# A change to a kernel

A Trainium2 kernel in raw Bass. Each change is traced through the code before it is run; then its result is given, and at the end why.

## The inputs

From the reference program:

~~~python
D_MODEL = 1024
BATCH = 1
SEQ = 256
DEPTH = 2
DEC_BATCH = 8
DEC_SEQ = 1
PAST_LEN = 2048
PAGE_SIZE = 128
F32 = jnp.float32
EPS = 1e-6
CHUNK = 128
N_EVEN = (DEPTH + 1) // 2
N_ODD = DEPTH // 2
D_FF = 2816
SSD_D_INNER = 2 * D_MODEL
SSD_HEAD_DIM = 64
SSD_HEADS = SSD_D_INNER // SSD_HEAD_DIM
SSD_GROUPS = 4
SSD_D_STATE = 128
SSD_CONV = 4
SSD_CONV_CH = SSD_D_INNER + 2 * SSD_GROUPS * SSD_D_STATE
RET_HEADS = 4
RET_QK = D_MODEL
RET_V = 2 * D_MODEL
RET_DK = RET_QK // RET_HEADS
RET_DV = RET_V // RET_HEADS
ROPE_BASE = 10000.0
AB_SIZES = (SSD_D_INNER, SSD_CONV_CH, SSD_HEADS, RET_QK, RET_QK, RET_V, RET_V)
IN_AB = sum(AB_SIZES)
M_HEADS = 4
M_QK = D_MODEL // 2
M_V = D_MODEL
M_DK = M_QK // M_HEADS
M_DV = M_V // M_HEADS
C_SIZES = (M_QK, M_QK, M_V, M_HEADS, M_HEADS, M_V)
IN_C = sum(C_SIZES)
MEM_LEN = 256
X_HEADS = 4
X_HEAD_DIM = D_MODEL // X_HEADS
kernel_name = 'hybrid_ssd_retention_mlstm_macaron_step'
~~~

The reference program's inputs, by name, type and shape:

~~~text
x_prompt: float32 [1, 256, 1024]
x_sample: float32 [8, 1, 1024]
cache_mem_k: float32 [2, 8, 256, 4, 256]
cache_mem_v: float32 [2, 8, 256, 4, 256]
state_conv: float32 [1, 8, 3, 3072]
state_ssm: float32 [1, 8, 32, 64, 128]
state_ret: float32 [1, 8, 4, 256, 512]
state_mlstm_c: float32 [1, 8, 4, 128, 256]
state_mlstm_n: float32 [1, 8, 4, 128]
state_mlstm_m: float32 [1, 8, 4]
mem_prompt: float32 [1, 256, 1024]
norm_ffn1: float32 [2, 1024]
w_ffn1_in: float32 [2, 1024, 5632]
w_ffn1_out: float32 [2, 2816, 1024]
norm_mix: float32 [2, 1024]
w_in_ab: float32 [1, 1024, 11296]
ssd_conv_w: float32 [1, 4, 3072]
ssd_conv_b: float32 [1, 3072]
ssd_dt_bias: float32 [1, 32]
ssd_a_log: float32 [1, 32]
ssd_d: float32 [1, 32]
ssd_norm: float32 [1, 2048]
w_out_ab: float32 [1, 4096, 1024]
w_in_c: float32 [1, 1024, 3080]
mlstm_i_bias: float32 [1, 4]
mlstm_f_bias: float32 [1, 4]
mlstm_norm: float32 [1, 1024]
w_out_c: float32 [1, 1024, 1024]
norm_xattn: float32 [2, 1024]
norm_mem: float32 [2, 1024]
w_xq: float32 [2, 1024, 1024]
w_xkv: float32 [2, 1024, 2048]
w_xo: float32 [2, 1024, 1024]
norm_ffn2: float32 [2, 1024]
w_ffn2_in: float32 [2, 1024, 5632]
w_ffn2_out: float32 [2, 2816, 1024]
norm_final: float32 [1024]
~~~

## The kernel

This version passes the check below. Parts that the changes do not touch are left out, as marked.

~~~python
from contextlib import ExitStack
import numpy as np
import concourse.bass as bass
from concourse import mybir
F32 = mybir.dt.float32
F32R = mybir.dt.float32r
ALU = mybir.AluOpType
ACT = mybir.ActivationFunctionType
AX = mybir.AxisListType.X
P = 128
D = 1024
KD = D // P
NP = 256
NS = 8
T = NP + NS
FF = 2816
KF = FF // P
EPS = 1e-6
# ... lines 19 to 21 left out
CT = CONV_CH // P
RH, RDK, RDV = 4, 256, 512
MH, MDK, MDV = 4, 128, 256
XH, XD, MEM = 4, 256, 256
SLOTS = 4
CHUNK = 2048
LEAD = 2
def build(nc, A, O):
    with ExitStack() as ctx:
        sem_of = lambda name: ctx.enter_context(nc.semaphore(name))
        base = (nc.sbuf_base + 63) // 64 * 64
        top = [base]
        def place(name, shape, dt=F32, at=None):
            n = int(np.prod(shape[1:])) * 4
            if at is None:
                at = top[0]
                top[0] += (n + 31) // 32 * 32
# ... lines 39 to 45 left out
        ident = place("ident", [P, P])
        ones = place("ones", [P, P])
        g1 = place("g1", [P, 112])
        g2 = place("g2", [P, 120])
        tab_at = top[0]
        rot = place("rot", [P, 4, T])
        rstd4 = place("rstd4", [P, 4, T], at=tab_at)
        dtab_at = top[0]
        dtab = place("dtab", [P, RH, NP])
        tail = place("tail", [P, 2 * RH])
        cols = place("cols", [P, 64])
        dcol = cols[:, 0:16]
        sel = place("sel", [40, NS], F32R)
# ... lines 59 to 64 stand in the diff
        sg = place("sg", [P, 2, T])
        ht = place("ht", [P, 2, T])
        acc = place("acc", [P, 2, T], at=gate_at)
        rstd1 = place("rstd1", [P, 1, T])
        REG = top[0]
        psum = ctx.enter_context(nc.psum_tensor("psum", [P, 8, 512], F32))
# ... lines 71 to 78 left out
        gate_ready = sem_of("gate_ready")
# ... lines 80 to 82 left out
        ms_done = sem_of("ms_done")
        sd_done = sem_of("sd_done")
        rstd_done = sem_of("rstd_done")
# ... lines 86 to 104 left out
        tot = dict(nx=0, xq=0, xacc=0, chunk=0, use=0, ffn=0, gate=0, stores=0, sq=0, grp=0, app=0, xt=0, tp=0)
        def link(eng, which, ins):
            count[which] += 1
            ins.then_inc(order[which], 1)
            eng.wait_ge(order[which], count[which])
# ... lines 110 to 112 left out
        stages = []
        class Stage:
            def sp(S, e): pass
            def pe(S, e): pass
            def act(S, e): pass
            def dve(S, e): pass
            def pool(S, e): pass
# ... lines 120 to 131 left out
        def behind(make):
# ... lines 133 to 139 left out
        class Linear(Stage):
            def __init__(S, W, n, kt, tiles, parts, rhs, ready=None, act=None, dve=None, cpu=1, cols=T, turned=False, per=0, kwise=None, pool=None, hooks=None, early=False, ahead=None, straight=False, mid=None):
# ... lines 142 to 158 left out
            def sp(S, e):
                def load(i, r):
                    slot = (S.c0 + r) % SLOTS
                    e.wait_ge(chunk_done, i * 4 + (S.c0 + r + 1))
                    for dst, src in S.parts(raw[:, slot, :], i, r):
                        e.dma_start(dst, src).then_inc(landed[slot], 16)
                walk(e, S.n, load)
            def split_hi(S, e, i, r):
# ... lines 167 to 169 left out
                nc.scalar.activation(whi[:, c % SLOTS, 0:m], raw[:, c % SLOTS, 0:m], ACT.Copy).then_inc(hi_done, 1)
            def split_lo(S, e, i, r):
# ... lines 172 to 174 left out
                nc.vector.tensor_tensor(wlo[:, c % SLOTS, 0:m], raw[:, c % SLOTS, 0:m], whi[:, c % SLOTS, 0:m].bitcast(F32),
                                        ALU.subtract).then_inc(lo_done, 1)
# ... lines 177 to 246 left out
            def hook(S, which, e, i, l, hooks=None):
# ... lines 248 to 250 left out
            def act(S, e):
                S.both(e, Linear.split_hi, S.eact, "act")
# ... lines 253 to 258 left out
            def dve(S, e):
                S.base = count["lin"]
                S.both(e, Linear.split_lo, S.edve, "dve")
                count["lin"] = S.base + S.per * (S.n // S.cpu)
            def chain(S, e, l):
                n = [0]
                def go(ins):
                    n[0] += 1
                    assert n[0] <= S.per
                    ins.then_inc(order["lin"], 1)
# ... lines 269 to 294 left out
        def residual(W, n, kt, tiles, parts, rhs, scale, gcol, ready=None, cpu=1, hooks=None, by_token=False, kwise=None):
# ... lines 296 to 328 left out
            def pool(S, e):
                e.wait_ge(bank_free, u0 + 2)
                e.memset(acc[:, :, :], 0.0).then_inc(acc_done, 1)
                def add(i, r):
# ... lines 333 to 347 left out
            def dve(e, l, par, use):
                e.tensor_scalar(dst[:, bass.ds(l * 2, 2), :], psum[:, 2 * par:2 * par + 2, 0:n], scale, None,
                                ALU.mult).then_inc(bank_free, 1)
# ... lines 351 to 353 left out
            def dve(e, l, par, use):
                e.scalar_tensor_tensor(out=dst[:, bass.ds(l * 2, 2), :], in0=psum[:, 2 * par:2 * par + 2, 0:T], scalar=scale, in1=rstd_two,
                                       op0=ALU.mult, op1=ALU.mult).then_inc(bank_free, 1)
            return dve
        class Stat(Stage):
            def __init__(S, src, groups, g, out, wait=None, n=T):
# ... lines 360 to 364 left out
            def act(S, e):
                for t in range(S.groups * S.g):
# ... lines 367 to 371 left out
                    if t % S.g == S.g - 1:
                        G = t // S.g
                        e.wait_ge(ms_done, S.g0 + G + 1)
                        nc.scalar.activation(S.out[:, G, 0:S.n], ms[:, 0:S.n], ACT.Sqrt).then_inc(sd_done, 1)
            def pe(S, e):
                for t in range(S.groups * S.g):
                    G = S.g0 + t // S.g
# ... lines 379 to 393 left out
        class Apply(Stage):
            def __init__(S, src, groups, g, rs, gcol, hi, lo, n=T, wait=None, out=None):
# ... lines 396 to 401 left out
            def scale(S, e, t):
                G = t // S.g
# ... lines 404 to 417 left out
            def dve(S, e):
# ... lines 419 to 421 left out
                for t in range(S.tiles):
                    ins = S.scale(e, t)
# ... lines 424 to 440 left out
        class XStat(Stage):
            def __init__(S):
                S.n, S.acc = tot["nx"], tot["xacc"]
                stages.append(S)
            def pe(S, e):
                e.wait_ge(acc_done, S.acc)
                e.matmul(psum[:, 5, 0:T], ones[:, :], acc[:, 0, :], start=True, stop=False)
                e.matmul(psum[:, 5, 0:T], ones[:, :], acc[:, 1, :], start=False, stop=True).then_inc(xss_done, 1)
# ... lines 449 to 454 left out
            def act(S, e):
                e.wait_ge(xms_done, S.n)
                nc.scalar.activation(rstd1[:, 0, :], rstd1[:, 0, :], ACT.Sqrt).then_inc(xsd_done, 1)
        class SplitX(Stage):
            def __init__(S, gcol, wait):
                S.gcol, S.wait, S.a0 = gcol, wait, tot["app"]
                tot["app"] += KD
                stages.append(S)
            def act(S, e):
                S.wait(e)
                for t in range(KD):
                    nc.scalar.activation(xnh[:, t, :], x[:, t, :], ACT.Copy, scale=g1[:, S.gcol + t:S.gcol + t + 1]).then_inc(xh_done, 1)
# ... lines 467 to 472 left out
        def after_norm(W, n, parts, stat=None, ahead=None, **kw):
            split = tot["app"] - KD
            ahead = dict(ahead or {})
            ahead[0] = behind(stat or XStat) + ahead.get(0, [])
            return Linear(W, n, KD, 2, parts, (xnh, xnl), kwise=split, ahead=ahead, **kw)
        class Turn(Stage):
            def __init__(S, items, ready=None, act_ready=None, dve_ready=None):
                S.items, S.ready, S.ar, S.dr = items, ready, act_ready, dve_ready
                S.n0 = tot["tp"]
                tot["tp"] += len(items)
                stages.append(S)
# ... lines 484 to 503 left out
            def act(S, e): S.run(e, 0)
            def dve(S, e): S.run(e, 1)
# ... lines 506 to 557 left out
        Turn(items, ready=lambda e: (e.wait_ge(x_in, 32), e.wait_ge(ident_in, 16)))
        x_ready = turned()
        class FirstSplit(Stage):
            def act(S, e):
                for r in range(LEAD):
                    linears[0].split_hi(e, 0, r)
            def dve(S, e):
                for r in range(LEAD):
                    linears[0].split_lo(e, 0, r)
# ... lines 567 to 569 left out
            def dve(S, e):
                e.wait_ge(consts, CONSTS)
                e.tensor_tensor(sel[:, :], ident[0:40, 0:NS], ident[0:40, 32:40], ALU.add).then_inc(sel_done, 1)
            def pe(S, e):
                e.wait_ge(sel_done, 1)
# ... lines 575 to 579 left out
        Turn(items, ready=lambda e: (e.wait_ge(p_in, 80), e.wait_ge(gains_in, 80)))
# ... lines 581 to 585 left out
        rows_turned, rows_hi, rows_lo = sem_of("rows_turned"), sem_of("rows_hi"), sem_of("rows_lo")
        tot["rows"] = 0
        class Rows40(Stage):
            def __init__(S, src, dst, tiles, bank0, ready):
                S.src, S.dst, S.n, S.bank0, S.ready = src, dst, tiles // 4, bank0, ready
                S.r0 = tot["rows"]
                tot["rows"] += S.n
# ... lines 593 to 602 left out
            def act(S, e):
                for j in range(S.n):
                    e.wait_ge(rows_turned, S.r0 + j + 1)
                    nc.scalar.activation(S.dst[0:40, j * 512:(j + 1) * 512], psum[0:40, S.bank0 + j % 2, :], ACT.Copy).then_inc(rows_hi, 1)
# ... lines 607 to 616 left out
        def ffn(layer, w_in, w_out, gcol, stat=None):
# ... lines 618 to 620 left out
            def act(e, l, par, use):
                e.wait_ge(gate_scaled, l + (q0 + 1))
                nc.scalar.activation(sg[:, par, :], sg[:, par, :], ACT.Silu).then_inc(gate_ready, 1)
# ... lines 624 to 637 left out
                def dve(S, e):
                    for q, n in kept:
                        e.wait_ge(q, n)
# ... lines 641 to 643 left out
                def pe(S, e):
                    e.wait_ge(h_ready, f0 + KF + 2)
            residual(w_out, 2 * KD, KF // 2, 1, by_rows(w_out, KF // 2), (Hh, Hl), 0.5, gcol,
                     ready=at_least(h_ready, f0 + KF // 2 + 2), cpu=2, hooks={0: [HReady()]}, by_token=True)
        G_FFN1, G_MIX, G_X, G_MEM, G_FFN2, G_FIN, G_SSD, G_M = 0, 16, 32, 48, 64, 80, 88, 104
# ... lines 649 to 652 left out
            def act(e, l, par, use):
                e.wait_ge(gate_scaled, l + (q0 + 1))
                b = (sg, ht)[par]
                nc.scalar.activation(b[:, :, :], b[:, :, :], func).then_inc(gate_ready, 1)
# ... lines 657 to 668 left out
        def all_of(*ws):
            return lambda e: [w(e) for w in ws] and None
        def at_least(s, n):
            return lambda e: e.wait_ge(s, n)
        SB = 5
# ... lines 674 to 678 left out
        def mixer_ab():
            W = A["w_in_ab"][0]
            R0, R1 = REG, REG + CT * T * 4
# ... lines 682 to 685 left out
            vf = place("vf", [P, 16, T], at=R1 + 16 * T * 4)
# ... lines 687 to 727 left out
            def conv_act(e, l, par, use):
# ... lines 729 to 731 left out
                for q in range(2):
                    ins = nc.scalar.activation(xbc[:, 2 * l + q:2 * l + q + 1, :], u[:, q:q + 1, :], ACT.Identity,
# ... lines 734 to 758 left out
                def dve(S, e):
                    e.wait_ge(consts, CONSTS)
                    link(e, "dve", e.tensor_tensor(rot[:, :, :], rot[:, :, :], rstd1[:, :, :].to_broadcast([P, 4, T]), ALU.mult))
# ... lines 762 to 793 left out
            ut_turn = behind(lambda: Turn([([(utail[:, t, :], P, 11, (t - t0) * P) for t in range(t0, t0 + 4)],
                   lambda e, bank, par, t0=t0: mv(e, par, ctok[:, t0 * P:(t0 + 4) * P], bank[0:11, :])) for t0 in range(0, CT, 4)],
                 ready=at_least(conv_own, 12)))
# ... lines 797 to 804 left out
                def pool(S, e):
                    ct_ready(e)
                    store(e, "pool", O[4].rearrange("l o j c -> (l o j) c"), ctok[0:3, :])
                    store(e, "pool", O[5][0, :, 2, :], ctok[3:11, :])
# ... lines 809 to 879 left out
            class SSDStart(Stage):
# ... lines 881 to 899 left out
                def act(S, e):
                    e.wait_ge(dte_done, 1)
                    nc.scalar.activation(dtE[:, :, :], psum[:, 7, 0:256].rearrange("p (j q) -> p j q", j=16), ACT.Copy).then_inc(dte_ready, 1)
            class SSDState(Stage):
                def __init__(S, j4):
                    S.j4 = j4
# ... lines 906 to 916 left out
                def act(S, e):
# ... lines 918 to 920 left out
                    nc.scalar.activation(hst[:, :, :], psum[:, 4 + S.j4 % 2, :].rearrange("p (j n) -> p j n", j=4), ACT.Copy).then_inc(st_out, 1)
# ... lines 922 to 945 left out
                def pe(S, e):
                    ssd_sums(e, 0)
            class SSDHeads(Stage):
                def __init__(S, s):
                    S.s = s
# ... lines 951 to 964 left out
                def gaps(S, e, h):
# ... lines 966 to 970 left out
                    for b in range(2):
                        ins = e.tensor_scalar(eb[:, h % 2, 2 * b * P:(2 * b + 1) * P], ps[:, b * P:(b + 1) * P],
                                              scT[:, b, h:h + 1], 0.0, ALU.subtract, ALU.max)
                    ins.then_inc(e_diag, 1)
# ... lines 975 to 1005 left out
            def ssd_out_pair(e, j):
# ... lines 1007 to 1010 left out
                e.scalar_tensor_tensor(out=v, in0=v, scalar=dcol[:, j:j + 1], in1=psum[:, 6 + j % 2, 0:NP], op0=ALU.mult,
                                       op1=ALU.add).then_inc(y_out_, 1)
# ... lines 1013 to 1020 left out
                def dve(S, e):
                    for j in (14, 15):
                        ssd_out_pair(e, j)
# ... lines 1024 to 1029 left out
            qs = place("qs", [P, 8, NS], at=R2 + 37376)
            gs = place("gs", [P, 16, NS], at=R2 + 37760)
            ks = place("ks", [P, 8, NS], at=R2 + 38784)
            qks = place("qks", [P, 8, NS], at=R2 + 39040)
            qkb = place("qkb", [P, RH, NS], at=R2 + 39296)
            k_tm = place("k_tm", [P, 2, 1024], at=R0 + 16 * T * 4)
# ... lines 1036 to 1039 left out
            bc_rows = Rows40(xbc[:, 16:24, :], BC.rearrange("p q n -> p (q n)"), 8, 4, all_of(qkv_out, at_least(y_out_, 16)))
            bc_rows_ready = tot["rows"]
            items = []
            for t in range(0, 16, 2):
                items.append(([(vf[:, t + q // 2, (q % 2) * P:(q % 2 + 1) * P], P, P, (q % 2) * 256 + (q // 2) * P) for q in range(4)],
                              lambda e, bank, par, t=t: mv(e, par, v_tm[:, :, t * P:(t + 2) * P], bank.rearrange("p (b n) -> p b n", b=2))))
            for h in range(4):
                def ev(e, bank, par, h=h):
                    for b in range(2):
                        ins = mv(e, par, k_tm[:, b, h * 256:(h + 1) * 256], bank[:, b * 256:(b + 1) * 256], scale=tail[:, 2 * h + b:2 * h + b + 1])
                    return ins
                items.append(([(kf[:, 2 * h + q // 2, (q % 2) * P:(q % 2 + 1) * P], P, P, (q % 2) * 256 + (q // 2) * P) for q in range(4)], ev))
            v_turn = behind(lambda: Turn(items[0:4], ready=all_of(qkv_out, at_least(y_out_, 16))))
            v_turn2 = behind(lambda: Turn(items[4:8]))
            k_turn = behind(lambda: Turn(items[8:12]))
            vt_ready = turned()
            hb_in = [sem_of(f"hb_in{i}") for i in range(4)]
            hb_out = [sem_of(f"hb_out{i}") for i in range(4)]
# ... lines 1058 to 1060 left out
            hy_done = sem_of("hy_done")
            ssd_out = sem_of("ssd_out")
            qk_made = sem_of("ret_qk_made")
            st_view = lambda t, u: t[0, u // 2].rearrange("(j two) d n -> (two d) j n", two=2)[:, 8 * (u % 2):8 * (u % 2) + 8, :]
            class SampleStart(Stage):
                def dve(S, e):
                    e.wait_ge(dte_ready, 1)
                    link(e, "dve", e.tensor_tensor(xdt[:, :, :], xbc[:, 0:16, NP:T], dtE[:, :, 0:NS], ALU.mult))
                    e.tensor_copy(qs[:, :, :], qf[:, :, NP:T])
                    e.tensor_copy(ks[:, :, :], kf[:, :, NP:T])
                    e.tensor_tensor(qks[:, :, :], qf[:, :, NP:T], kf[:, :, NP:T], ALU.mult).then_inc(qk_made, 1)
            class SSDSample(Stage):
                def __init__(S, u):
                    S.u = u
                def load(S, e, u):
                    e.dma_start(hb[:, u % 4, :, :], st_view(A["state_ssm"], u)).then_inc(hb_in[u % 4], 16)
                def pool(S, e):
                    u = S.u
                    if u == 0:
# ... lines 1080 to 1103 stand in the diff
                def pe(S, e):
                    u = S.u
                    if u == 0:
                        e.wait_ge(rows_lo, bc_rows_ready)
                    if u >= 2:
                        e.wait_ge(hy_done, 8 * (u - 1))
# ... lines 1110 to 1116 stand in the diff
                        v, n = hb[:, u % 4, j, :], (j // 4) * P
                        ins = e.scalar_tensor_tensor(out=v, in0=psum[:, 4 + u % 2, n:n + P], scalar=xdt[:, 8 * (u % 2) + j, b:b + 1],
                                                     in1=v, op0=ALU.mult, op1=ALU.add)
                    ins.then_inc(h_new, 1)
                    e.wait_ge(h_new, u + 1)
                    for j in range(8):
                        n, c = 8 * u + j, 256 + (j // 4) * P
                        if n >= 4:
# ... lines 1125 to 1130 stand in the diff
            ro_out = sem_of("ret_out_copied")
            rS_done = sem_of("ret_state_done")
            rS_out = sem_of("ret_state_copied")
            rS_stored = [sem_of("ret_state_stored0"), sem_of("ret_state_stored1")]
            class RetScores(Stage):
                def __init__(S, h, before):
                    S.h, S.before = h, before
# ... lines 1138 to 1152 left out
            class RetValues(Stage):
                def __init__(S, n):
                    S.n = n
                def pe(S, e):
                    n, h = S.n, S.n // 2
                    e.wait_ge(ra_ready, h + 1)
                    if n >= 1:
                        e.wait_ge(ro_out, n)
# ... lines 1161 to 1166 left out
                def act(S, e):
                    n = S.n
                    e.wait_ge(ro_done, n + 1)
                    nc.scalar.activation(vf[:, 2 * n:2 * n + 2, 0:NP], psum[:, 7, :].rearrange("p (q n) -> p q n", q=2), ACT.Copy).then_inc(ro_out, 1)
            class RetState(Stage):
                def __init__(S, i, before):
                    S.i, S.before = i, before
# ... lines 1174 to 1180 left out
                def act(S, e):
# ... lines 1182 to 1185 left out
                    nc.scalar.activation(rst[:, i % 2, :], psum[:, 6, :], ACT.Copy).then_inc(rS_out, 1)
                    e.wait_ge(rS_out, i + 1)
                    e.dma_start(O[8][0, 0, i // 2, (i % 2) * P:(i % 2 + 1) * P, :], rst[:, i % 2, :]).then_inc(rS_stored[i % 2], 16)
            vsx = place("vsx", [40, 2048], F32R, at=R0 + 16 * T * 4)
            sb = place("sb", [P, SB, 2, 512], at=R2 + 16896)
            buf = s_buf
            sdec = sem_of("ret_decayed")
# ... lines 1193 to 1208 stand in the diff
                    e.wait_ge(s_new, i - 1)
                b, h = item(i)
                spread40(e, psum[:, 6 + i % 2, :], b, vsx[:, h * 512:(h + 1) * 512]).then_inc(vb_done, 1)
            class RetLoad(Stage):
                def pool(S, e):
                    e.wait_ge(ro_done, 2 * RH)
                    e.wait_ge(rS_done, 2 * RH)
# ... lines 1216 to 1219 left out
            class RetStart(Stage):
                def pe(S, e):
                    e.wait_ge(qk_made, 1)
                    e.wait_ge(hy_done, 16 * NS)
                    for d in range(2):
                        m = e.matmul(psum[:, 5, QC:QC + 32], ones[:, :], qks[:, d:8:2, :], start=d == 0, stop=d == 1)
# ... lines 1226 to 1233 stand in the diff
                def pool(S, e):
                    j = S.i + SB
                    if j < N_RET:
                        e.wait_ge(s_out[buf(j)], 16 * (j // SB))
                        load_s(e, j)
                def pe(S, e):
                    i = S.i
                    b, h = item(i)
# ... lines 1242 to 1254 stand in the diff
                    e.dma_start(sv(O[9], i), sb[:, buf(i), :, :]).then_inc(s_out[buf(i)], 16)
                def act(S, e):
                    i = S.i
                    if i >= 2:
                        S.keep(e, i - 2)
                    e.wait_ge(s_used, i + 1)
                    v = sb[:, buf(i), :, :]
                    nc.scalar.activation(v, v, ACT.Copy, scale=gam[item(i)[1]]).then_inc(sdec, 1)
                    if i == N_RET - 1:
                        S.keep(e, i - 1)
                        S.keep(e, i)
                def update(S, e, i):
                    b, h = item(i)
                    e.wait_ge(sdec, i + 1)
                    e.wait_ge(vb_done, i + 1)
                    for d in range(2):
                        v = sb[:, buf(i), d, :]
                        ins = e.scalar_tensor_tensor(out=v, in0=psum[:, 6 + i % 2, :], scalar=ks[:, 2 * h + d, b:b + 1], in1=v,
                                                     op0=ALU.mult, op1=ALU.add)
                    ins.then_inc(s_new, 1)
                def dve(S, e):
                    if S.i >= 1:
                        S.update(e, S.i - 1)
                    if S.i == N_RET - 1:
                        S.update(e, S.i)
            yh = place("yh", [P, 16, T], F32R, at=R1)
            yl = place("yl", [P, 16, T], F32R, at=R0)
            y = xbc[:, 0:16, :]
            def gated_late(dst, stash, q0, final, ready=None):
                def act(e, l, par, use):
# ... lines 1285 to 1287 left out
                    nc.scalar.activation(b[:, :, 0:NP], b[:, :, 0:NP], ACT.Silu).then_inc(gate_ready, 1)
                def mul(e, l, par):
                    e.wait_ge(gate_ready, l + (q0 + 1))
                    d = dst[:, 2 * l:2 * l + 2, 0:NP]
                    ins = e.tensor_tensor(d, d, (sg, ht)[par][:, :, 0:NP], ALU.mult)
                    if l == final - 1:
                        ins.then_inc(y_gated, 1)
                def dve(e, l, par, use):
                    if l == 0 and ready:
                        ready(e)
# ... lines 1298 to 1301 left out
                    def dve(S, e):
                        mul(e, final - 1, (tot_use0 + final - 1) % 2)
# ... lines 1304 to 1308 left out
            az, dz, z_last = gated_late(y, zs, qz, 8)
            class SSDOut(Stage):
                def dve(S, e):
                    e.wait_ge(hy_done, 16 * NS)
                    e.wait_ge(gate_ready, qz + 8)
                    v = xbc[:, 0:16, NP:T]
                    link(e, "dve", e.tensor_tensor(v, v, dcol[:, :].unsqueeze(2).to_broadcast([P, 16, NS]), ALU.mult))
                    link(e, "dve", e.tensor_tensor(v, v, ysm[:, :, :], ALU.add))
                    e.tensor_tensor(v, v, zs[:, :, :], ALU.mult).then_inc(ssd_out, 1)
            after_state = lambda i: at_least(rS_out, i + 1)
            after_scores = lambda h: at_least(ra_ready, h + 1)
            points = [[bc_rows, SampleStart()] + v_turn, v_turn2, k_turn,
                      [RetScores(0, vt_ready)],
                      [RetValues(0), RetState(0, after_scores(0))],
                      [RetValues(1), RetScores(1, after_state(0))],
                      [RetValues(2), RetState(1, after_scores(1))],
                      [RetValues(3), RetScores(2, after_state(1))],
                      [RetValues(4), RetState(2, after_scores(2))],
                      [RetValues(5), RetScores(3, after_state(2))],
# ... lines 1328 to 1337 stand in the diff
            rl_ = place("rl", [P, 16, T], F32R, at=R1 + 16 * T * 4)
            qg = tot["gate"]
            tot["gate"] += 8
# ... lines 1341 to 1376 stand in the diff
                return behind(lambda: Stat(xbc[:, t4(G), :], 1, 4, rstd4[:, G:G + 1, :], first if G == 0 else None))
            def y_apply(G):
                return behind(lambda: Apply(xbc[:, t4(G), :], 1, 4, rstd4[:, G:G + 1, :], G_SSD + 4 * G, yh[:, t4(G), :], yl[:, t4(G), :]))
            def r_stat(G):
                return behind(lambda: Stat(vf[:, t4(G), :], 1, 4, rstd_r[:, G:G + 1, :], lambda e, t: e.wait_ge(ro_out, 2 * G + 2) if t == 0 else None, n=NP))
# ... lines 1382 to 1417 stand in the diff
                def parts(dst, i, r):
                    v = dst[:, 0:16 * P].rearrange("p (k n) -> p k n", k=16)
                    src = Wo[half * 2048:(half + 1) * 2048, :].rearrange("(k p) n -> p k n", p=P)
                    for a, b in ((0, 8), (8, 16)):
                        yield v[:, a:b, :], src[:, a:b, bass.ds(i * 512 + r * P, P)]
                return parts
            def add_y(e, l, par, use):
# ... lines 1425 to 1439 stand in the diff
        KR = 8
        kc_in = [sem_of(f"kc_in{i}") for i in range(KR)]
        vc_in = [sem_of(f"vc_in{i}") for i in range(4)]
        xbuf = None
        def cross_buffers():
            R = REG
# ... lines 1446 to 1462 left out
        def cross(layer):
# ... lines 1464 to 1469 left out
            W = A["w_xkv"][layer]
# ... lines 1471 to 1480 left out
                def dve(S, e):
                    for q, n in kept:
                        e.wait_ge(q, n)
            stages.append(Load())
# ... lines 1485 to 1488 left out
            mem_turn = behind(lambda: Turn([([(B.mtok[:, q % 2, (k + q // 2) * P:(k + q // 2 + 1) * P], P, P, q * P) for q in range(4)],
                lambda e, bank, par, k=k: mv(e, par, B.mT[:, k:k + 2, :], bank.rearrange("p (k n) -> p k n", k=2))) for k in range(0, KD, 2)],
                ready=at_least(X["mem_in"], 16 * (layer + 1))))
# ... lines 1492 to 1500 left out
                def pool(S, e):
                    mem_split(e)
                    for u in range(4):
                        load_v(e, u)
# ... lines 1505 to 1508 left out
            class SampleScores(Stage):
                def __init__(S, b):
                    S.b = b
                    S.bank = 4 + 2 * (b % 2)
# ... lines 1513 to 1526 left out
                def dve(S, e):
                    b = S.b
                    e.wait_ge(X["qb"], NS * lc + b + 1)
                    for m_ in range(2):
                        u = 2 * b + m_
                        e.wait_ge(kc_in[u % KR], 16 * (2 * NS // KR * lc + u // KR + 1))
                        for h in range(XH):
                            k = B.kc[u // 4 % 2][:, u % 4, h * XD:(h + 1) * XD]
                            ins = e.tensor_tensor_reduce(k, k, psum[:, S.bank + h // 2, (h % 2) * XD:(h % 2 + 1) * XD], XD ** -0.5, 0.0,
                                                         ALU.mult, ALU.add, B.sc[:, m_, b * XH + h:b * XH + h + 1])
                        ins.then_inc(X["kused"], 1)
            units = [SampleScores(b) for b in range(NS)]
            class SplitQ(Stage):
                def act(S, e):
                    qt_ready(e)
                    nc.scalar.activation(B.qth[:, :, :], B.qtm[:, :, :], ACT.Copy).then_inc(X["qh"], 1)
                def dve(S, e):
                    e.wait_ge(X["qh"], lc + 1)
                    e.tensor_tensor(B.qtl[:, :, :], B.qtm[:, :, :], B.qth[:, :, :].bitcast(F32), ALU.subtract).then_inc(X["ql"], 1)
# ... lines 1546 to 1564 left out
                def act(S, e):
                    s_ready(e)
                    e.wait_ge(X["smax"], lc + 1)
                    nc.scalar.activation(B.ps_[:, :], B.ps_[:, :], ACT.Exp, bias=B.sst[:, 1:2], accum_out=B.sst[:, 2:3]).then_inc(X["sexp"], 1)
# ... lines 1569 to 1571 left out
            class MaskProbs(Stage):
                def pool(S, e):
                    if lc:
                        e.wait_ge(X["sol"], lc)
                    e.memset(B.pm[:, :, :], 0.0).then_inc(X["pm"], 1)
                def dve(S, e):
# ... lines 1578 to 1582 left out
                    e.tensor_tensor(B.pml[:, :, :], B.pm[:, :, :], B.pmh[:, :, :].bitcast(F32), ALU.subtract).then_inc(X["pml"], 1)
                def act(S, e):
                    e.wait_ge(X["pm"], 2 * lc + 2)
                    nc.scalar.activation(B.pmh[:, :, :], B.pm[:, :, :], ACT.Copy).then_inc(X["pmh"], 1)
            class SplitV(Stage):
                def __init__(S, b):
                    S.b = b
                def act(S, e):
# ... lines 1591 to 1593 left out
                    for m_ in range(2):
# ... lines 1595 to 1597 left out
                        nc.scalar.activation(B.vh[:, b % 2, m_, :], B.vc[:, b % 2, m_, :], ACT.Copy).then_inc(X["vh"], 1)
                def dve(S, e):
                    b = S.b
                    for m_ in range(2):
                        e.wait_ge(X["vh"], 2 * (NS * lc + b) + m_ + 1)
                        e.tensor_tensor(B.vl[:, b % 2, m_, :], B.vc[:, b % 2, m_, :], B.vh[:, b % 2, m_, :].bitcast(F32),
                                        ALU.subtract).then_inc(X["vl"], 1)
            class SampleValues(Stage):
                def __init__(S, b):
                    S.b = b
# ... lines 1608 to 1627 left out
                def dve(S, e):
                    e.wait_ge(X["spv"], 2 * NS * (lc + 1))
                    e.tensor_copy(B.ost[:, :, :], psum[0:NS, 4:6, :]).then_inc(X["ost"], 1)
            class SampleOut(Stage):
# ... lines 1632 to 1636 left out
                def act(S, e):
                    e.wait_ge(X["spo"], lc + 1)
                    nc.scalar.activation(B.oh[:, :, NP:T], psum[:, 5, 0:64].rearrange("p (t b) -> p t b", t=KD), ACT.Copy).then_inc(X["soh"], 1)
                def dve(S, e):
                    e.wait_ge(X["soh"], lc + 1)
                    e.tensor_tensor(B.ol[:, :, NP:T], psum[:, 5, 0:64].rearrange("p (t b) -> p t b", t=KD), B.oh[:, :, NP:T].bitcast(F32),
                                    ALU.subtract).then_inc(X["sol"], 1)
# ... lines 1644 to 1705 left out
                def act(S, e):
                    for i in range(8):
                        e.wait_ge(X["pv"], 8 * lc + i + 1)
                        nc.scalar.activation(B.oh[:, i, 0:NP], psum[:, 2 + i % 2, 0:NP], ACT.Copy).then_inc(X["oh"], 1)
                def dve(S, e):
                    for i in range(8):
                        e.wait_ge(X["oh"], 8 * lc + i + 1)
                        e.tensor_tensor(B.ol[:, i, 0:NP], psum[:, 2 + i % 2, 0:NP], B.oh[:, i, 0:NP].bitcast(F32), ALU.subtract).then_inc(X["ol"], 1)
            stages.append(Values())
            Wo = A["w_xo"][layer]
            residual(Wo, 4, KD, 2, by_cols(Wo, 0), (B.oh, B.ol), 1.0, G_FFN2 + 8 * layer, ready=all_of(at_least(X["sol"], lc + 1), at_least(X["ol"], 8 * lc + 8)))
        def mixer_c():
            W = A["w_in_c"][0]
# ... lines 1719 to 1725 left out
            qk = place("cqk", [P, 4, 384], at=R2 + 12288)
# ... lines 1727 to 1786 left out
                    e.tensor_scalar(cols[0:4, 46:47], gr[:, 7, NP - 1:NP], -1.0, None, ALU.mult).then_inc(S_["rows"], 1)
# ... lines 1788 to 1812 left out
            for h in (0, 2):
                def ev(e, bank, par, h=h):
                    for b in range(2):
                        for i in range(2):
                            c = (h + i) * P
                            ins = mv(e, par, ktm[:, b, c:c + P], bank[:, b * 256 + i * P:b * 256 + (i + 1) * P], scale=gcs[:, 2 + b, h + i:h + i + 1])
# ... lines 1819 to 1825 left out
            v_rows = Rows40(v, vsr, 8, 6, t_ready)
# ... lines 1827 to 1933 left out
                def pe(S, e):
                    e.wait_ge(S_["qn"], was_["qn"] + 1)
                    e.wait_ge(S_["bgd"], was_["bgd"] + 1)
                    e.matmul(psum[:, 2, 128:160], ones[:, :], qn[:, :, :].rearrange("p b h -> p (b h)"), start=True, stop=True).then_inc(S_["dns"], 1)
                def pool(S, e):
                    for b in range(4):
                        e.dma_start(cb[:, b, :, :], cview(A["state_mlstm_c"], b)).then_inc(cin[b], 16)
# ... lines 1941 to 1963 left out
                def keep(S, e, b):
                    e.wait_ge(S_["cnew"], was_["cnew"] + b + 1)
                    e.dma_start(cview(O[11], b), cb[:, b % 4, :, :]).then_inc(cout[b % 4], 16)
# ... lines 1967 to 2018 left out
            def dve(S, e):
                e.wait_ge(rstd_done, 1)
# ... lines 2021 to 2032 left out
        Apply(x, 1, KD, rstd1, G_FIN, None, None, out=yT)
        y_scaled = sem_of("y_scaled")
        class Mark(Stage):
            def dve(S, e):
                nc.vector.memset(ms[:, 0:1], 0.0).then_inc(y_scaled, 1)
# ... lines 2038 to 2047 left out
        Turn(items, ready=lambda e: e.wait_ge(y_scaled, 1))
# ... lines 2049 to 2099 left out
def kernel(**inputs):
# ... lines 2101 to 2104 left out
    for name, a in {**inputs, **constants()}.items():
        a = np.ascontiguousarray(a)
        arrays[f"in_{name}"] = a
        A[name] = nc.dram_tensor(f"in_{name}", a.shape, mybir.dt.from_np(a.dtype), kind="ExternalInput").ap()
# ... lines 2109 to 2112 left out
~~~

## The check

Each version is built for the chip and then run in the instruction-level simulator with its race detector on. The run must end, and the outputs must be finite and agree with the reference within bounds. A version can fail by a data race, a semaphore race, a deadlock, NaN or inf, wrong values, a read of memory that it has not written, or a refusal by the build. The simulator fills memory that was never written with NaN and refuses most reads of bytes that still belong to an earlier tile. The race detector takes semaphore waits and drains, with what follows from them, as order. Queue order serves between TensorE's matmuls and transposes, except in the row-tile case below; on another engine it does not order a compute instruction's write after an earlier compute instruction's read, whatever the distance. It also counts as data races, when nothing orders them, two engines on one PSUM bank and 32-partition quadrant, reads included; two matmuls from different row tiles of one tiling mode into one bank and quadrant; and two Pool instructions in which different Q7 cores both read or both write the same 16 partitions, the cores being counted from each operand's start partition. A wait on an engine's compute instruction covers its earlier compute instructions. Most reads of SBUF or PSUM bytes last written under another tensor's name are refused, padding included.

## Change 1, to the kernel above

~~~diff
--- before.py
+++ after.py
@@ -59,6 +59,7 @@
         norm_at = top[0]
         sq = place("sq", [P, 2, T])
         ms = place("ms", [P, T])
+        rstdm_at = top[0]
         rstdm = place("rstdm", [P, 1, T])
         xt = place("xt", [P, 3, T])
         gate_at = top[0]
@@ -1080,24 +1081,22 @@
                         e.wait_ge(y_done, 32)
                         for i in range(4):
                             S.load(e, i)
-                    if u + 4 < 2 * NS:
-                        e.wait_ge(hb_out[u % 4], 16 * (u // 4 + 1))
-                        e.wait_ge(hy_done, 8 * (u + 1))
-                        S.load(e, u + 4)
+                    if 1 <= u < 2 * NS - 3:
+                        e.wait_ge(hb_out[(u - 1) % 4], 16 * ((u - 1) // 4 + 1))
+                        e.wait_ge(hy_done, 8 * u)
+                        S.load(e, u + 3)
                 def act(S, e):
                     u, b = S.u, S.u // 2
                     if u == 0:
                         e.wait_ge(dte_ready, 1)
+                    if u >= 2:
+                        S.keep(e, u - 2)
                     e.wait_ge(hb_in[u % 4], 16 * (u // 4 + 1))
                     for j in range(8):
                         v = hb[:, u % 4, j, :]
                         jj = 8 * (u % 2) + j
                         ins = nc.scalar.activation(v, v, ACT.Copy, scale=dtE[:, jj, NS + b:NS + b + 1])
                     ins.then_inc(dec_done, 1)
-                    if u >= 1:
-                        S.keep(e, u - 1)
-                    if u == 2 * NS - 1:
-                        S.keep(e, u)
                 def keep(S, e, u):
                     e.wait_ge(h_new, u + 1)
                     e.dma_start(st_view(O[7], u), hb[:, u % 4, :, :]).then_inc(hb_out[u % 4], 16)
@@ -1110,7 +1109,10 @@
                     c = 256 * (u % 2)
                     spread40(e, psum[:, 4 + u % 2, :].rearrange("p (q n) -> p q n", q=2), u // 2, BC[:, :, c:c + 256]).then_inc(bcb_done, 1)
                 def dve(S, e):
-                    u, b = S.u, S.u // 2
+                    if S.u >= 1:
+                        S.update(e, S.u - 1)
+                def update(S, e, u):
+                    b = u // 2
                     e.wait_ge(bcb_done, u + 1)
                     e.wait_ge(dec_done, u + 1)
                     for j in range(8):
@@ -1125,6 +1127,14 @@
                             e.wait_ge(hy_done, n - 3)
                         e.tensor_tensor_reduce(jk[:, j % 4, :], hb[:, u % 4, j, :], psum[:, 4 + u % 2, c:c + P],
                                                1.0, 0.0, ALU.mult, ALU.add, ysm[:, 8 * (u % 2) + j, b:b + 1]).then_inc(hy_done, 1)
+            class SSDEnd(SSDSample):
+                def pool(S, e): pass
+                def pe(S, e): pass
+                def act(S, e):
+                    S.keep(e, 2 * NS - 2)
+                    S.keep(e, 2 * NS - 1)
+                def dve(S, e):
+                    S.update(e, 2 * NS - 1)
             rs_done = sem_of("ret_scores")
             ra_ready = sem_of("ret_att")
             ro_done = sem_of("ret_out_done")
@@ -1193,16 +1203,20 @@
             vb_done = sem_of("ret_vb")
             s_new = sem_of("ret_s_new")
             s_used = sem_of("ret_s_used")
-            rsm_out = sem_of("ret_sample_out")
             qk_sum = sem_of("ret_qk_sum")
+            q_set, rr_copied, ret_tail = sem_of("ret_q_set"), sem_of("ret_rows_copied"), sem_of("ret_tail")
+            qm = place("qm", [P, 2, 2, 64], at=rstdm_at)
+            rrow = place("rrow", [P, 2, 512], at=R0 + 16 * T * 4)
             gam = [1.0 - 2.0 ** (-5 - h) for h in range(RH)]
             item = lambda i: (i % NS, i // NS)
             sv = lambda t, i: t[0, i % NS, i // NS].rearrange("(two p) n -> p two n", two=2)
             N_RET = NS * RH
-            OC, QC = 384, 0
+            QC = 0
+            row_of = lambda h: slice(64 + 32 * (h % 2), 64 + 32 * (h % 2) + NS)
             def load_s(e, i):
                 e.dma_start(sb[:, buf(i), :, :], sv(A["state_ret"], i)).then_inc(s_in[buf(i)], 16)
-            v_rows = Rows40(vf, vsx, 16, 6, all_of(at_least(ro_out, 2 * RH), at_least(rS_out, 2 * RH)))
+            v_rows = [Rows40(vf[:, 0:8, :], vsx[:, 0:1024], 8, 6, all_of(at_least(ro_out, 2 * RH), at_least(rS_out, 2 * RH))),
+                      Rows40(vf[:, 8:16, :], vsx[:, 1024:2048], 8, 6, at_least(rows_lo, tot["rows"] + 2))]
             v_rows_ready = tot["rows"]
             def v_row(e, i):
                 if i >= 2:
@@ -1226,8 +1240,16 @@
                     m.then_inc(qk_sum, 1)
                     e.wait_ge(rows_lo, v_rows_ready)
                 def dve(S, e):
+                    link(e, "dve", e.memset(qm[:, :, :, :], 0.0))
+                    for h in range(2):
+                        set_q(e, h)
                     e.wait_ge(qk_sum, 1)
                     e.tensor_copy(qkb[:, :, :], psum[:, 5, QC:QC + 32].rearrange("p (h b) -> p h b", h=RH)).then_inc(qk_made, 1)
+                    e.wait_ge(qk_made, 2)
+                    v = vf[:, :, NP:T].rearrange("p (h t) b -> p h t b", h=RH)
+                    e.tensor_tensor(v, v, qkb[:, :, :].unsqueeze(2).to_broadcast([P, RH, 4, NS]), ALU.mult)
+            def set_q(e, h):
+                e.tensor_copy(qm[:, h % 2, :, 0:64:9], qs[:, 2 * h:2 * h + 2, :]).then_inc(q_set, 1)
             class RetItem(Stage):
                 def __init__(S, i):
                     S.i = i
@@ -1242,13 +1264,14 @@
                     v_row(e, i)
                     if i == 0:
                         e.wait_ge(qk_made, 2)
-                    elif b == 0:
-                        e.wait_ge(rsm_out, h)
+                    if b == 0:
+                        e.wait_ge(q_set, h + 1)
+                        if h >= 2:
+                            e.wait_ge(rr_copied, h - 1)
                     e.wait_ge(s_in[buf(i)], 16 * (i // SB + 1))
-                    for t in range(4):
-                        c = OC + (4 * h + t) * NS + b
-                        for d in range(2):
-                            m = e.matmul(psum[:, 5, c:c + 1], sb[:, buf(i), d, t * P:(t + 1) * P], qs[:, 2 * h + d, b:b + 1], start=d == 0, stop=d == 1)
+                    for d in range(2):
+                        m = e.matmul(psum[row_of(h), 5, :], qm[:, h % 2, d, b * NS:(b + 1) * NS], sb[:, buf(i), d, :],
+                                     start=b == 0 and d == 0, stop=b == NS - 1 and d == 1)
                     m.then_inc(s_used, 1)
                 def keep(S, e, i):
                     e.wait_ge(s_new, i + 1)
@@ -1328,10 +1351,10 @@
                       [RetValues(6), RetState(3, after_scores(3))],
                       [RetValues(7), RetState(4, after_state(3))],
                       [RetState(5, after_state(4))], [RetState(6, after_state(5))], [RetState(7, after_state(6)), RetLoad()],
-                      [v_rows]]
+                      [v_rows[0]]]
             for u in range(15):
                 points[u + 1].append(SSDSample(u))
-            points[15].extend([SSDSample(15), z_last, SSDOut(), RetStart()])
+            points[15].append(z_last)
             Linear(W, 8, KD, 2, by_cols(W, 0), (xnh, xnl), act=az, dve=dz, mid={c: points[2 * c] for c in range(8)},
                    hooks={c: points[2 * c + 1] for c in range(8)})
             rh_ = place("rh", [P, 16, T], F32R, at=R2)
@@ -1341,36 +1364,55 @@
             ag, dg, g_last = gated_late(vf, gs, qg, 8, ready=at_least(ro_out, 2 * RH))
             rss = place("rss", [P, RH, NS], at=R2 + 38272)
             rstd_r = place("rstd_r", [P, RH, NP], at=dtab_at)
-            r_v, r_hi, r_lo = sem_of("ret_row_scaled"), sem_of("ret_row_hi"), sem_of("ret_row_lo")
-            class RetOut(Stage):
+            class RetCopy(Stage):
                 def __init__(S, h):
                     S.h = h
                 def dve(S, e):
                     h = S.h
-                    if h == 0:
-                        e.wait_ge(qk_made, 2)
                     e.wait_ge(s_used, NS * (h + 1))
-                    v = vf[:, 4 * h:4 * h + 4, NP:T]
-                    qk = qkb[:, h, :].unsqueeze(1).to_broadcast([P, 4, NS])
-                    o = psum[:, 5, OC + 4 * NS * h:OC + 4 * NS * (h + 1)].rearrange("p (t b) -> p t b", t=4)
-                    link(e, "dve", e.tensor_tensor(v, v, qk, ALU.mult))
-                    e.scalar_tensor_tensor(out=v, in0=o, scalar=gam[h], in1=v, op0=ALU.mult, op1=ALU.add).then_inc(rsm_out, 1)
+                    e.tensor_scalar(rrow[row_of(h), h // 2, :], psum[row_of(h), 5, :], gam[h], None, ALU.mult).then_inc(rr_copied, 1)
+                    if h + 2 < RH:
+                        set_q(e, h + 2)
+            r8 = vf[:, :, NP:T]
+            heads = lambda a: a.rearrange("p (h t) b -> p h t b", h=RH)
+            sqs = sq[:, 0, 0:P].rearrange("p (t b) -> p t b", b=NS)
+            class RetOut(Stage):
+                def __init__(S):
+                    S.grp = tot["grp"]
+                def pe(S, e):
+                    e.wait_ge(rr_copied, RH)
+                    e.wait_ge(ms_done, S.grp)
+                    for t in range(16):
+                        r = row_of(t // 4)
+                        m = e.transpose(psum[:, 4, t * NS:(t + 1) * NS], rrow[r, t // 8, (t % 4) * P:(t % 4 + 1) * P], ident[r, r])
+                    m.then_inc(ret_tail, 1)
+                def dve(S, e):
+                    e.wait_ge(ret_tail, 1)
+                    e.tensor_tensor(r8, r8, psum[:, 4, 0:P].rearrange("p (t b) -> p t b", b=NS), ALU.add).then_inc(ret_tail, 1)
+                def act(S, e):
+                    e.wait_ge(ret_tail, 2)
+                    nc.scalar.activation(sqs, r8, ACT.Square).then_inc(ret_tail, 1)
             class RetSplit(Stage):
-                def __init__(S, h):
-                    S.h, S.grp = h, tot["grp"]
-                    S.t4 = slice(4 * h, 4 * h + 4)
-                def dve(S, e):
-                    h, t4 = S.h, S.t4
-                    v = vf[:, t4, NP:T]
-                    e.wait_ge(rstd_done, S.grp)
-                    e.wait_ge(gate_ready, qg + 2 * h + 2)
-                    link(e, "dve", e.tensor_tensor(v, v, rss[:, h:h + 1, :].to_broadcast([P, 4, NS]), ALU.mult))
-                    e.tensor_tensor(v, v, gs[:, t4, :], ALU.mult).then_inc(r_v, 1)
-                    e.wait_ge(r_hi, h + 1)
-                    e.tensor_tensor(rl_[:, t4, NP:T], v, rh_[:, t4, NP:T].bitcast(F32), ALU.subtract).then_inc(r_lo, 1)
+                def pe(S, e):
+                    e.wait_ge(ret_tail, 3)
+                    for t in range(4):
+                        m = e.matmul(psum[:, 4, 0:RH * NS], ones[:, :], heads(sqs)[:, :, t, :], start=t == 0, stop=t == 3)
+                    m.then_inc(ret_tail, 1)
+                def dve(S, e):
+                    e.wait_ge(ret_tail, 4)
+                    e.tensor_scalar(rss[:, :, :], psum[:, 4, 0:RH * NS].rearrange("p (h b) -> p h b", h=RH), 1.0 / RDV, EPS, ALU.mult, ALU.add).then_inc(ret_tail, 1)
+                    e.wait_ge(gate_ready, qg + 8)
+                    link(e, "dve", e.tensor_tensor(r8, r8, gs[:, :, :], ALU.mult))
+                    e.wait_ge(ret_tail, 6)
+                    link(e, "dve", e.reciprocal(rss[:, :, :], rss[:, :, :]))
+                    e.tensor_tensor(heads(r8), heads(r8), rss[:, :, :].unsqueeze(2).to_broadcast([P, RH, 4, NS]), ALU.mult).then_inc(ret_tail, 1)
+                    e.wait_ge(ret_tail, 8)
+                    e.tensor_tensor(rl_[:, :, NP:T], r8, rh_[:, :, NP:T].bitcast(F32), ALU.subtract).then_inc(ret_tail, 1)
                 def act(S, e):
-                    e.wait_ge(r_v, S.h + 1)
-                    nc.scalar.activation(rh_[:, S.t4, NP:T], vf[:, S.t4, NP:T], ACT.Copy).then_inc(r_hi, 1)
+                    e.wait_ge(ret_tail, 5)
+                    nc.scalar.activation(rss[:, :, :], rss[:, :, :], ACT.Sqrt).then_inc(ret_tail, 1)
+                    e.wait_ge(ret_tail, 7)
+                    nc.scalar.activation(rh_[:, :, NP:T], r8, ACT.Copy).then_inc(ret_tail, 1)
             t4 = lambda G: slice(4 * G, 4 * G + 4)
             def y_stat(G):
                 first = lambda e, t: (e.wait_ge(ssd_out, 1), e.wait_ge(y_gated, 1), [e.wait_ge(q, 64) for q in rS_stored]) if t == 0 else None
@@ -1382,36 +1424,36 @@
             def r_apply(G):
                 stored_h = (lambda e: [e.wait_ge(q, 64) for q in hb_out] and None) if G == 0 else None
                 return behind(lambda: Apply(vf[:, t4(G), :], 1, 4, rstd_r[:, G:G + 1, :], None, rh_[:, t4(G), :], rl_[:, t4(G), :], n=NP, wait=stored_h))
-            def s_stat(h):
-                return behind(lambda: Stat(vf[:, t4(h), NP:T], 1, 4, rss[:, h:h + 1, :], lambda e, t: e.wait_ge(rsm_out, h + 1) if t == 0 else None, n=NS))
-            ret_at = [[RetItem(0), RetItem(1)], [RetItem(2), RetItem(3)]] + [[RetItem(s + 2)] for s in range(2, 30)] + [[], [], []]
+            ret_at = [[] for _ in range(33)]
+            ret_at[0] = [v_rows[1], SSDSample(15)]
+            ret_at[1] = [SSDEnd(15), SSDOut()]
+            ret_at[2] = [RetStart()]
+            slot = lambda i: 3 + i * 26 // N_RET
+            for i in range(N_RET):
+                ret_at[slot(i)].append(RetItem(i))
             for h in range(RH):
-                ret_at[8 * h + 6].insert(0, RetOut(h))
-            ahead = {0: r_stat(0), 1: y_stat(0)}
-            hook = {0: [], 1: y_apply(0)}
-            ahead[2] = r_stat(1)
+                ret_at[slot(NS * h + NS - 1) + 1].insert(0, RetCopy(h))
+            ahead, hook = {}, {0: [], 1: []}
+            ahead[1] = r_stat(0)
+            ahead[2] = y_stat(0)
             hook[2] = r_apply(0)
-            ahead[3] = y_stat(1)
-            hook[3] = y_apply(1)
-            ret_at[7].extend(s_stat(0))
-            ret_at[8].append(RetSplit(0))
-            ahead[4] = r_stat(2) + y_stat(2)
-            hook[4] = r_apply(1)
-            ahead[5] = y_stat(3)
+            ahead[3] = r_stat(1) + y_stat(1)
+            hook[3] = y_apply(0)
+            ahead[4] = y_stat(2)
+            hook[4] = y_apply(1) + r_apply(1)
+            ahead[5] = r_stat(2) + y_stat(3)
             hook[5] = y_apply(2)
-            ahead[6] = r_stat(3)
             hook[6] = y_apply(3)
             y_split = xn_wait()
+            ahead[7] = r_stat(3)
             hook[7] = [g_last] + r_apply(2)
-            ret_at[15].extend(s_stat(1))
-            ret_at[16].append(RetSplit(1))
             Linear(W, 8, KD, 2, by_cols(W, 9248), (xnh, xnl), act=ag, dve=dg, mid={c: ret_at[2 * c] for c in range(8)}, ahead=ahead,
                    hooks={c: hook[c] + ret_at[2 * c + 1] for c in range(8)})
             steps_over.extend([(cb_done, 4), (cb_ready, 4), (bc_done, 32), (bc_free, 32), (e_diag, 32), (e_done, 32), (att_ready, 32),
                                (y_done, 32), (y_out_, 16), (dte_done, 1), (dte_ready, 1), (xw_ready, 16), (st_done, 16), (st_out, 4),
                                (dec_done, 2 * NS), (bcb_done, 2 * NS), (h_new, 2 * NS), (hy_done, 16 * NS), (ssd_out, 1), (rs_done, RH),
                                (ra_ready, RH), (ro_done, 2 * RH), (ro_out, 2 * RH), (rS_done, 2 * RH), (rS_out, 2 * RH),
-                               (sdec, NS * RH), (vb_done, NS * RH), (s_new, NS * RH), (s_used, NS * RH), (rsm_out, RH),
+                               (sdec, NS * RH), (vb_done, NS * RH), (s_new, NS * RH), (s_used, NS * RH), (rr_copied, RH), (q_set, RH),
                                (qk_made, 2), (qk_sum, 1), (y_gated, 2)])
             Wo = A["w_out_ab"][0]
             def one_half(half):
@@ -1425,15 +1467,12 @@
                 xs = x[:, l:l + 1, :]
                 e.tensor_tensor(xs, xs, psum[:, 2 * par:2 * par + 1, 0:T], ALU.add).then_inc(bank_free, 1)
             hook = {0: r_apply(3)}
-            ret_at[23].extend(s_stat(2))
-            ret_at[24].append(RetSplit(2))
-            ret_at[31].extend(s_stat(3))
-            ret_at[32].append(RetSplit(3))
+            ret_at[30].append(RetOut())
+            ret_at[31].append(RetSplit())
             Linear(Wo, KD, 16, 1, one_half(0), (yh, yl), ready=y_split, dve=add_y, mid={c: ret_at[16 + 2 * c] for c in range(8)},
                    hooks={c: hook.get(c, []) + ret_at[17 + 2 * c] for c in range(8)})
-            stages.extend(ret_at[32])
             r_split = xn_wait()
-            residual(Wo, KD, 16, 1, one_half(1), (rh_, rl_), 1.0, G_X, ready=all_of(r_split, at_least(r_lo, RH)))
+            residual(Wo, KD, 16, 1, one_half(1), (rh_, rl_), 1.0, G_X, ready=all_of(r_split, at_least(ret_tail, 9)))
             pending.extend((q, n) for q, n in zip(s_out, ret_moves))
         X = {n: sem_of("x_" + n) for n in ("mem_in", "score", "nmax", "exp", "prob", "pv", "oh", "ol", "qb", "kused", "smax", "sexp", "sprob",
                                            "spv", "soh", "sol", "qh", "ql", "vh", "vl", "pm", "pmh", "pml", "ost", "spo")}
~~~

### Trace

1. The hunks in order.
 - `rstdm_at` names the address of `rstdm`.
 - SSDSample: Pool reloads one stage later (`hb`, `hb_out`, `hy_done`), ACT keeps `u-2`, DVE runs `update(u-1)`.
 - SSDEnd keeps units 14 and 15 and updates 15.
 - New semaphores `q_set`, `rr_copied`, `ret_tail`; `qm` on `rstdm`'s bytes, `rrow` at `R0 + 16*T*4`; `v_rows` is split in two Rows40.
 - RetStart clears and fills `qm`, and multiplies `vf[:, :, NP:T]` by `qkb`.
 - RetItem makes two matmuls into bank 5, partitions `row_of(h)`.
 - Of the four stages that were added to `points[15]`, only `z_last` stays there.
 - RetCopy moves bank 5 to `rrow`; RetOut transposes into bank 4; RetSplit computes the norm, gate and split.
 - `ret_at`, `ahead` and `hook` are rescheduled; `steps_over` and the final `ready` follow.

2. Does the SSDSample pipeline lock? At u=0 Pool loads 0 to 3, ACT decays 0, PE spreads 0 and DVE does nothing. At u=1 DVE updates 0, and Pool waits `hb_out[0]` >= 16 and `hy_done` >= 8, then loads 4. The store of 0 is `keep(0)` in ACT's stage 2, whose `h_new` >= 1 comes from DVE stage 1. ACT stage 2 then needs `hb_in[2]`, loaded at the start. At u=7 Pool waits `hb_out[2]` >= 32 (store of 6, ACT stage 8) and loads 10. ACT stage 8 needs load 8, made in Pool stage 5. At u=12 it waits `hb_out[3]` >= 48 and loads 15. All 16 units are loaded.

3. PE stage u waits `hy_done` >= 8*(u-1), meaning update(u-2), which DVE runs in stage u-1. At u=15 that is 112, made in stage 14. SSDEnd updates 15, reaching `hy_done` 128, and ACT keeps 14 and 15, so each `hb_out` reaches 64. SSDOut follows SSDEnd in `ret_at[1]`. No cycle appears.

4. Is `qm` filled as read? It holds 2*2*64*4 = 1024 bytes, against 1056 for `rstdm`. The memset covers it all and `link` waits for it. `0:64:9` gives the 8 elements 0, 9, ..., 63. Item b reads columns 8b to 8b+7, whose only nonzero column is 9b, or column b of that group. Row b of the output thus receives sample b alone. Heads 2 and 3 rewrite a half after `e.wait_ge(s_used, NS * (h + 1))`, which covers all PE readers. Whether old readers of `rstdm` are behind lies in lines left out.

5. Do the bank 5 groups hold? Head 0 writes partitions 64:72 (quadrant 2), head 1 writes 96:104 (quadrant 3). `start` is set only at b=0, d=0. The Trainium skill, PSUM page, gives the zero region as the bank times the written quadrants, so head 1's start leaves head 0's bits alone. DVE copying head 0 in quadrant 2 while PE writes quadrant 3 is a different quadrant. Head 2 waits `rr_copied` >= 1. These matmuls contract over all 128 partitions, so they share one row tile. The `qks` sums in bank 5 are copied before `qk_made` reaches 2, which item 0 awaits. This closes.

6. Is `rrow` safe on `vsx`'s address? `vsx` occupies partitions 0 to 39; `rrow` is written and read only at 64:72 and 96:104. The older `k_tm` shares the bytes on all partitions, but its PE readers precede items on PE, and RetCopy waits `s_used`. For h = 0..3 the slots (row_of, h//2) are (64,0), (96,0), (64,1), (96,1); t=0..15 reads exactly those. Bytes match.

7. Does RetStart's write of `vf[:, :, NP:T]` pass the transposes of `v_rows[1]`? DVE waits `qk_sum`, incremented by a PE instruction behind those transposes. That wait covers them.

8. Schedule: slot(7)=8, so RetCopy(0) is at 9; slot(16)=16 for head 2's first item; slot(31)=28, RetCopy(3) at 29, RetOut at 30, RetSplit at 31. The producers come first.

9. RetOut on PE. `r = row_of(t // 4)` is 64:72 for t=0..3, 96:104 for t=4..7, 64:72 for t=8..11, 96:104 for t=12..15. Each call is `e.transpose(psum[:, 4, t * NS:(t + 1) * NS], rrow[r, ...], ident[r, r])`. The data operand has 8 partitions and 128 columns, and the result has 128 partitions and 8 columns. The contraction is therefore over 8 rows that start at 64 or 96.

10. Which row tile does each take? The Trainium skill's TensorE page says the row part of the tile position comes from where the operands start in SBUF, in 32-row steps. So t=3 runs in row tile 64 and t=4 in row tile 96, with the same full column span, hence one tiling mode. Both write all 128 partitions of bank 4: t=3 columns 24:32, t=4 columns 32:40. The question is whether anything orders them.

11. The loop has no wait between trips; only the last transpose has `then_inc(ret_tail, 1)`. The waits before it, `rr_copied` and `ms_done`, precede all sixteen. Queue order does not serve across these row tiles, and the PSUM page says that two TensorE writes from different row tiles of one mode into one bank and quadrant raise a collision, and that separating them falls to software. Disjoint columns do not help, since the rule goes by bank and quadrant. The pairs t=3/4, 7/8 and 11/12 all cross tiles. This is a data race on every schedule.

12. The rest of the tail. `ret_tail` runs PE 1, DVE 2, ACT 3, PE 4, DVE 5, ACT 6, DVE 7, ACT 8, DVE 9, each behind a wait that chains to the previous one, so no semaphore race. RetSplit's sum over `sqs` writes bank 4 after DVE's read (2) through ACT's 3. `rss` is scaled, square-rooted, then inverted after `ret_tail` >= 6, which is right. The gating by `gs` waits `qg + 8`. The values look right: gam*q·S plus qk*v, then norm and gate.

13. The pipeline, group flags, aliases and semaphore chain close on the printed lines. The certain fault is RetOut's run of transposes, which alternates between row tiles 64 and 96 into bank 4 with no wait. Nothing found earlier outranks it. The forecast is a data race reported in PSUM bank 4.

Verdict before the run: it fails with a data race (chance of passing: 9 in 100).

### Result

The version deadlocked.

~~~text
DeadlockException: Deadlock detected!
simulate(): machine quiescent with 44 timeline(s) still parked — deadlock:
  core 0 I-10715: parked on SemWait { wait: SyncWait { sync_type: semaphore, id: 142, ant_name: Some("rows_turned"), wait_mode: sem_ge_imm, wait_value: Some(5), wait_reg: None }, receive_overhead_ns: 8 }
  core 0 I-13611: parked on SemWait { wait: SyncWait { sync_type: semaphore, id: 143, ant_name: Some("rows_hi"), wait_mode: sem_ge_imm, wait_value: Some(5), wait_reg: None }, receive_overhead_ns: 7 }
  core 0 I-16252: parked on SemWait { wait: SyncWait { sync_type: semaphore, id: 232, ant_name: Some("ssd_out"), wait_mode: sem_ge_imm, wait_value: Some(1), wait_reg: None }, receive_overhead_ns: 8 }
  core 0 I-17954: parked on SemWait { wait: SyncWait { sync_type: semaphore, id: 106, ant_name: Some("chunk_done"), wait_mode: sem_ge_reg, wait_value: None, wait_reg: Some("SP_tmp_17108") }, receive_overhead_ns: 0 }
  core 0 I-3134: parked on SemWait { wait: SyncWait { sync_type: semaphore, id: 144, ant_name: Some("rows_lo"), wait_mode: sem_ge_imm, wait_value: Some(6), wait_reg: None }, receive_overhead_ns: 29 }
[cut]
~~~

## Trying a fix

The printed part of the message, which is cut, parks waits on `rows_turned` >= 5, `rows_hi` >= 5, `rows_lo` >= 6 and `ssd_out` >= 1. `bc_rows` takes `tot["rows"]` to 2. Python builds the first Rows40 of `v_rows` next, taking it to 4, before it evaluates `at_least(rows_lo, tot["rows"] + 2)`. The second Rows40 thus waits for 6, a count its own rows 5 and 6 must supply; change 1's `+ 2` set this off. The rest queues behind. The repair must wait for 4, the splits of the first half, which frees banks 6 and 7. Steps 10 and 11 also found a race behind the deadlock: RetOut transposes from row tiles 64 and 96 share bank 4. Odd heads go to bank 5, free once `rr_copied` is 4, so no semaphore count moves.

~~~diff
--- before.py
+++ after.py
@@ -1217,5 +1217,5 @@
                 e.dma_start(sb[:, buf(i), :, :], sv(A["state_ret"], i)).then_inc(s_in[buf(i)], 16)
             v_rows = [Rows40(vf[:, 0:8, :], vsx[:, 0:1024], 8, 6, all_of(at_least(ro_out, 2 * RH), at_least(rS_out, 2 * RH))),
-                      Rows40(vf[:, 8:16, :], vsx[:, 1024:2048], 8, 6, at_least(rows_lo, tot["rows"] + 2))]
+                      Rows40(vf[:, 8:16, :], vsx[:, 1024:2048], 8, 6, at_least(rows_lo, tot["rows"]))]
             v_rows_ready = tot["rows"]
             def v_row(e, i):
@@ -1385,9 +1385,13 @@
                     for t in range(16):
                         r = row_of(t // 4)
-                        m = e.transpose(psum[:, 4, t * NS:(t + 1) * NS], rrow[r, t // 8, (t % 4) * P:(t % 4 + 1) * P], ident[r, r])
+                        c = (4 * (t // 8) + t % 4) * NS
+                        m = e.transpose(psum[:, 4 + t // 4 % 2, c:c + NS], rrow[r, t // 8, (t % 4) * P:(t % 4 + 1) * P], ident[r, r])
                     m.then_inc(ret_tail, 1)
                 def dve(S, e):
                     e.wait_ge(ret_tail, 1)
-                    e.tensor_tensor(r8, r8, psum[:, 4, 0:P].rearrange("p (t b) -> p t b", b=NS), ALU.add).then_inc(ret_tail, 1)
+                    for q in range(2):
+                        v = heads(r8)[:, q:RH:2, :, :]
+                        ins = e.tensor_tensor(v, v, psum[:, 4 + q, 0:8 * NS].rearrange("p (h t b) -> p h t b", h=2, t=4), ALU.add)
+                    ins.then_inc(ret_tail, 1)
                 def act(S, e):
                     e.wait_ge(ret_tail, 2)
~~~

The second Rows40 now waits for 4, which the first one and `bc_rows` supply, so PE goes on. In RetOut each bank receives one row tile: heads 0 and 2 in bank 4, heads 1 and 3 in bank 5, 64 columns each, and the two adds read them back in that layout. New risk: a user of bank 5 in left-out lines, or an earlier reader of the bytes under `qm`. The run never reached the tail, so a further hidden fault is quite possible. Chance of passing: 62 in 100.

The patched version passed the check.

The run confirms that the patched version ends and agrees with the reference; it was not run on a chip. The `rows_lo` hunk cures the hang and keeps the split of `v_rows`. The RetOut hunk was not run apart, so neither it nor the race it addresses is proven by a run. That bank 5 is free there, and that `rows_lo` counts splits which free banks 6 and 7, rests partly on left-out lines. Nothing of the change is given up except bank 4 as the one target, and DVE makes two adds for one.

## Why change 1 failed

The rule that decides the hang is Python's evaluation order together with the count kept by `tot["rows"] += S.n`. A wait must be met by increments that do not themselves depend on it; they may come from a later stage on another engine. Before the change a single `Rows40` served all 16 tiles, and its `ready` named only `ro_out` and `rS_out`, so its `ready` could not wait on its own rows. A chip would hang too, because the Trainium skill's page on debugging hangs names an unsatisfiable set of semaphore waits as a cause. No run on a chip was made.

The tail has its own rule: queue order does not serve across row tiles of one tiling mode in one bank and quadrant. Here every transpose writes all 128 partitions, so each row tile needs its own bank, or a wait or an explicit drain. Before the change the sample outputs came from matmuls over all 128 partitions, in one row tile.

The trace in hindsight. Step 7 mentioned the transposes of `v_rows[1]` but never worked out its `ready`. Step 1 listed the split, and no later step counted the `+ 2`. The totals 2, 4 and 6 from `tiles // 4` would have shown it. Step 13's claim that the semaphore chain closes therefore fails, and its forecast of a reported data race did not come true. Step 3's "No cycle appears" left out `v_rows[1]`, which `ret_at[0]` places ahead of `SSDSample(15)`, and step 8 checked only RetItem, RetCopy, RetOut and RetSplit.

Steps 9 to 11 describe a second fault, which breaks a stated rule of the checker and of the PSUM page that step 11 cites. The failing run did not report it, since the hang comes earlier. The patched version does not have it: each of the two banks receives one row tile.

To carry over. When one stage that bumps a running total is split into several built in one expression, evaluate every count argument in Python's order and check that the wait is met by increments that do not depend on that wait.
